# A change to a kernel

A Trainium2 kernel in Tile. Each change is traced through the code before it is run; then its result is given, and at the end why.

## The inputs

From the reference program:

~~~python
D_MODEL = 1024
BATCH = 1
SEQ = 128
DEPTH = 2
DEC_BATCH = 1
DEC_SEQ = 512
PAST_LEN = 128
GRID_W = 64
EPS = 1e-6
CHUNK = 64
SHORT_CONV = 3
N_EVEN = (DEPTH + 1) // 2
N_ODD = DEPTH // 2
HY_W = D_MODEL // 2
HY_ORDER = 2
HY_EMB = 33
HY_BANDS = (HY_EMB - 1) // 2
HY_FILTER_HIDDEN = 64
HY_TARGET = 1e-2
HY_FAST = 0.3
HY_SLOW = 1.5
M_HEADS = 4
M_DH = (D_MODEL // 2) // M_HEADS
M_W = M_HEADS * M_DH
EV_CONV = 3 * HY_W + 2 * M_W
EV_PROJ = EV_CONV + 2 * M_W + 4 * M_HEADS
EV_OUT_IN = HY_W + M_W
SSD_INNER = 2 * D_MODEL
SSD_HEADDIM = 64
SSD_HEADS = SSD_INNER // SSD_HEADDIM
SSD_GROUPS = 8
SSD_HPG = SSD_HEADS // SSD_GROUPS
SSD_STATE = 128
SSD_CONV_DIM = SSD_INNER + 2 * SSD_GROUPS * SSD_STATE
OD_PROJ = SSD_INNER + SSD_CONV_DIM + 2 * SSD_HEADS
FFN_HIDDEN = -(-8 * D_MODEL // (3 * 256)) * 256
kernel_name = "hybrid_hyena_mlstm_ssd_prefix_diffusion_step"
~~~

The reference program's inputs, by name, type and shape:

~~~text
x_prompt: float32 [1, 128, 1024]
x_sample: float32 [1, 512, 1024]
state_mlstm_C: float32 [1, 1, 2, 4, 128, 128]
state_mlstm_n: float32 [1, 1, 2, 4, 128]
state_mlstm_m: float32 [1, 1, 2, 4]
state_ssd: float32 [1, 1, 2, 32, 64, 128]
c: float32 [1, 1024]
c_ctx: float32 [1024]
mod_w: float32 [2, 1024, 6144]
mod_b: float32 [2, 6144]
norm1_g: float32 [2, 1024]
norm2_g: float32 [2, 1024]
ffn_w1: float32 [2, 1024, 2816]
ffn_w3: float32 [2, 1024, 2816]
ffn_w2: float32 [2, 2816, 1024]
final_g: float32 [1024]
ev_in_w: float32 [1, 1024, 3600]
ev_conv_w: float32 [1, 3, 2560]
ev_conv_b: float32 [1, 2560]
hy_w1: float32 [1, 33, 64]
hy_b1: float32 [1, 64]
hy_w2: float32 [1, 64, 64]
hy_b2: float32 [1, 64]
hy_w3: float32 [1, 64, 2048]
hy_freq: float32 [1, 64]
hy_bias: float32 [1, 2, 512]
m_gate_b: float32 [1, 16]
m_norm_g: float32 [1, 512]
ev_out_w: float32 [1, 1024, 1024]
od_in_w: float32 [1, 1024, 6208]
od_conv_w: float32 [1, 3, 4096]
od_conv_b: float32 [1, 4096]
ssd_dt_bias: float32 [1, 2, 32]
ssd_A_log: float32 [1, 2, 32]
ssd_D: float32 [1, 32]
ssd_norm_g: float32 [1, 2048]
od_out_w: float32 [1, 2048, 1024]
~~~

## The kernel

This version passes the check below. Parts that the changes do not touch are left out, as marked.

~~~python
from contextlib import nullcontext
import numpy as np
import concourse.bass as bass
import concourse.tile as tile
from concourse import mybir
F32 = mybir.dt.float32
F32R = mybir.dt.float32r
BF16 = mybir.dt.bfloat16
AF = mybir.ActivationFunctionType
ALU = mybir.AluOpType
T = 640
NC = 128
TA = 384
SEGS = ((0, 128), (128, 384), (384, 640))
GRP = ((0, 384), (384, 640))
CLS = ((0, 128, 0), (128, 640, 1))
LAG = 3
HT = 1
# ... lines 19 to 34 stand in the diff
NF = 7
NR = 8
PS = dict(mm=4, aux=3, md=1)
PM = dict(mm=3, aux=5)
HB = 10
# ... lines 40 to 42 left out
PD = "md"
PI = "md"
# ... lines 45 to 57 left out
def units(tiles):
# ... lines 59 to 68 left out
def layout(P):
    P = {k: np.asarray(v) for k, v in P.items()}
    A = {}
# ... lines 72 to 81 left out
    modb = np.repeat(P["mod_b"].reshape(2, 6, 8, 128).transpose(3, 0, 1, 2)[..., None], 2, -1)
    g = np.stack([P["norm1_g"][0], P["norm2_g"][0], P["norm1_g"][1], P["norm2_g"][1], P["final_g"]])
    ng = np.repeat(g.reshape(5, 8, 128).transpose(2, 0, 1)[..., None], 2, -1)
# ... lines 85 to 140 left out
    A["evw"] = units(np.concatenate([weight_tiles(wg), wt[16:20], wt[12:16], wo, wt[EV_ORDER]], 0))
# ... lines 142 to 236 left out
    A.update(selq=selq, selv=selv, onq=onq, onv=onv, dmask=dm, ind=ind, gm=gm)
class Kern:
    def __init__(self, tc, I, O):
        self.tc, self.nc, self.I, self.O = tc, tc.nc, I, O
    def build(self):
        tc = self.tc
        with tc.tile_pool(name="const", bufs=1) as cp, \
             tc.tile_pool(name="w", bufs=1) as wp, \
             tc.tile_pool(name="hbuf", bufs=1) as hp, \
             tc.tile_pool(name="tmp", bufs=1) as tp, \
             tc.tile_pool(name="dram", bufs=1, space=bass.MemoryType.DRAM) as dp:
# ... lines 248 to 250 left out
            rp = tc.tile_pool(name="root", bufs=1, side="right", reuse_waits="tile")
# ... lines 252 to 254 left out
            with self.psum("o", mm=3, aux=3, md=2):
                last = self.odd()
# ... lines 257 to 263 left out
    class PsumPhase:
        def __init__(self, k, name):
            self.k, self.pool = k, k.tc.tile_pool(name="ps" + name, bufs=1, space=bass.MemoryType.PSUM,
# ... lines 267 to 271 left out
    def tick(self, n=1):
        for _ in range(n):
            while self.bg:
                try:
                    next(self.bg[0])
# ... lines 277 to 282 left out
    def even(self):
        nc, tc, I = self.nc, self.tc, self.I
        right = dict(bufs=1, side="right", reuse_waits="tile")
        cvp = tc.tile_pool(name="cv", bufs=1, reuse_waits="tile")
        self.cv = cvp.__enter__()
        with tc.tile_pool(name="mat", **right) as matp:
            with tc.tile_pool(name="qkv", **right) as vp:
# ... lines 290 to 314 stand in the diff
                    self.tick(99)
                    self.settle()
                with self.psum("m", **PM), tc.tile_pool(name="ml", **right) as mp:
                    self.mlstm(mp)
                    self.z = [None] * 4
                    self.hyena_in(get, range(HB), "mm")
                    self.tick(99)
            with self.psum("h", fw=4, iv=3, md=1), tc.tile_pool(name="hy", **right) as yp:
# ... lines 323 to 328 left out
                self.get = self.stream(I["evow"], NE)
                n, m, Y = 0, HB, {}
                for i, step in enumerate(HS.split()):
                    if i == MD:
                        self.bg.append(self.mod(1, HM, yp, 2))
                    if step[0] == "h":
                        self.hyena_in(get, range(m, m + int(step[1])), "iv")
                        m += int(step[1])
                    elif step[0] == "x":
# ... lines 338 to 346 left out
                    else:
                        o, half = int(step[1]), int(step[2])
# ... lines 349 to 386 left out
    def load_mats(self, p, after=None):
        nc, I = self.nc, self.I
        if after is not None:
# ... lines 390 to 397 left out
    def load_inv(self, p, m, after=None):
        nc, I = self.nc, self.I
        if after is not None:
            nc.gpsimd.tensor_copy(m[:, :, 0, 0:1], after.unsqueeze(1).to_broadcast([128, 8, 1]))
# ... lines 402 to 405 left out
        self.invc = p.tile([128, 2, 2, 132], F32R, name="invc")
        nc.gpsimd.dma_start(self.invc, I["invc"])
        self.fix = p.tile([128, 258], F32R, name="fix")
        nc.gpsimd.dma_start(self.fix, I["fix"])
# ... lines 410 to 419 stand in the diff
        c2 = float(np.float32(2 * np.pi - c1))
# ... lines 421 to 427 stand in the diff
        nc.gpsimd.tensor_copy(c[:, 0:1], after)
        nc.sync.dma_start(c, self.I["hyc"])
        self.fl = dict(delta=c[:, 0:512], negt=c[:, 512:524], sgn=c[:, 524:525])
        w = p.tile([128, 2048], F32R, name="hyw3")
        for i in range(4):
            cs = slice(512 * i, 512 * i + 512)
            r = self.t(p, (128, 512), ("kw0", "kw1", "ksum", "win")[i])
            nc.gpsimd.tensor_copy(r[:, 0:1], after)
            nc.sync.dma_start(r, self.I["hyw3"][:, cs])
            nc.scalar.activation(w[:, cs], r, AF.Copy)
            nc.vector.tensor_tensor(w[64:128, cs], r[64:128], w[64:128, cs].bitcast(F32), op=ALU.subtract)
        self.fl["hyw3"] = w
    def sines(self, p, a, b):
        nc = self.nc
        w2, hv = b[:, 0:64], b[:, 64:67]
        fb = p.tile([64, 2], F32, name="hyfb")
        nc.vector.tensor_scalar(fb, hv[:, 1:3], hv[:, 0:1], None, op0=ALU.mult)
        h2, h2l = (p.tile([128, 1536], F32R, name=n) for n in ("h2", "h2l"))
# ... lines 446 to 460 stand in the diff
            cs = slice(512 * i, 512 * i + 512)
# ... lines 462 to 469 stand in the diff
        self.kd = self.dp.tile([2, 4, 128, 2, 512], F32, name="kd")
        self.kdc = self.dp.tile([2, 2, 128, 512], F32, name="kdc")
        tt, pool, add, sub = nc.vector.tensor_tensor, nc.gpsimd.tensor_tensor, ALU.add, ALU.subtract
        fl = lambda v: v.rearrange("p a b -> p (a b)")
        for o, half in [(o, h) for o in range(2) for h in range(2)]:
            acc = self.t(p, (128, 2, 256), "kacc", 1)
            parts_ = []
            for ut in range(2):
                s, d = self.windowed(p, h2, o, half, [F * 256 + ut * 128 for F in range(4)],
                                     [F * 2 + ut for F in range(4)], acc, ut == 0)
                f = self.t(p, (128, 4, 256), "kb", 6)
# ... lines 481 to 484 left out
                H = self.t(p, (128, 4, 256), "kb", 6, F32R)
                L = self.t(p, (128, 4, 256), "kb", 6, F32R)
                self.split(fl(f), fl(H), fl(L))
                parts_.append((H, L))
                yield
            self.hy_norm(acc, 0, o, half, 128)
            for q in range(4):
                ps = self.ps("aux")
                for f in range(2):
                    for ut in range(2):
                        H, L = parts_[ut]
                        mh, ml = (self.fwd[q, s][:, ut, 128 * f:128 * f + 128] for s in range(2))
                        o_ = ps[:, 256 * f:256 * f + 256]
# ... lines 498 to 511 left out
            H = self.t(p, (128, 2, 256), "kb", 6, F32R)
            L = self.t(p, (128, 2, 256), "kb", 6, F32R)
            self.split(fl(f), fl(H), fl(L))
            ps = self.ps("aux")
            for q in range(2):
                o_ = ps[:, 256 * q:256 * q + 256]
# ... lines 518 to 525 left out
    def windowed(self, p, h2, o, half, c0, tcol, acc, first):
# ... lines 527 to 529 left out
        for j in range(2):
            win = self.t(p, (128, 2, 256), "win", 1)
            ps = self.ps("aux")
            for i in range(2):
                F = 2 * j + i
                nc.scalar.activation(win[:, i], f_["delta"][:, 256 * half:256 * half + 256], AF.Exp,
                                     scale=f_["negt"][:, tcol[F]:tcol[F] + 1])
                w = j * 1024 + o * 512 + 256 * half
                o_, cs, ws = ps[:, 256 * i:256 * i + 256], slice(c0[F], c0[F] + 128), slice(w, w + 256)
# ... lines 539 to 554 left out
        ps = self.ps("aux")
# ... lines 556 to 561 left out
    def shifts(self, pool, p, scale=1.0, bias=0.0):
# ... lines 563 to 565 left out
    def conv(self, p, y, w, raw=None):
        nc = self.nc
        U = self.U[self.nconv % len(self.U)]
        self.nconv += 1
        src = ((1, 0, p[0][:, 0:128]), (130, 128, p[0][:, 128:384]), (386, 384, p[1][:, 0:256]))
# ... lines 571 to 583 left out
    def hy_forward(self, p, half, o):
        nc = self.nc
        fl = lambda v: v.rearrange("p a b -> p (a b)")
        pa, pd, pc = self.ps("fw"), self.ps("fw"), self.ps("fw")
# ... lines 588 to 605 left out
        src = {"a": (aH, aL), "d": (dH, dL)}
        Y = {}
        for par in range(2):
            C, S = self.ps("fw"), self.ps("fw")
            for ps, q, (H, L) in ((C, 2 * par, src["ad"[par]]), (S, 2 * par + 1, src["da"[par]])):
                for f in range(2):
                    o_ = ps[:, 256 * f:256 * f + 256]
# ... lines 613 to 621 left out
            if half:
                slots = [self.hb(x, 2 * par + i, 512) for i in range(2) for x in "HL"]
            else:
                slots = [self.t(p, (128, 512), f"Y{par}{i}", 1, F32R) for i in range(4)]
            Y["re", par], Y["im", par] = slots[0:2], slots[2:4]
            self.spectral(p, C, S, kC, kS, 512, 256 if par == 0 else 0, slots)
        C = self.ps("fw")
        for q in range(2):
            o_ = C[:, 256 * q:256 * q + 256]
# ... lines 631 to 636 left out
        slots = [self.t(p, (128, 256), f"Yc{i}", 2, F32R) for i in range(4)]
# ... lines 638 to 640 left out
    def hy_inverse(self, p, half, o, Y):
        nc = self.nc
        for ci in range(2):
            ct = 2 * half + ci
            cs = slice(128 * ci, 128 * ci + 128)
            z, gate = self.z[ct], self.t(p, (128, 641), "gate", 1)
            nc.sync.dma_start(gate, self.cvd[4 * (o + 1) + ct])
            pv, pvc = (self.hnorm[:, s, o, ct:ct + 1] for s in range(2))
            U, V = self.ps("iv"), self.ps("iv")
# ... lines 650 to 661 left out
            for q, nm in enumerate(("re", "im")):
                H, L = Y[nm, 2]
                nc.tensor.matmul(Uc[:, 0:132], H[:, cs], self.invc[:, 0, q], start=q == 0, stop=False)
                nc.tensor.matmul(Uc[:, 0:132], L[:, cs], self.invc[:, 0, q], start=False, stop=False)
                nc.tensor.matmul(Uc[:, 0:132], H[:, cs], self.invc[:, 1, q], start=False, stop=q == 1)
            us = self.t(p, (128, 390), "us", 1)
            nc.scalar.activation(us[:, 0:258], U[:, 0:258], AF.Copy, scale=pv)
            nc.scalar.activation(us[:, 258:390], Uc[:, 0:132], AF.Copy, scale=pvc)
            y = self.t(p, (128, 641), "hyy", 1)
            stt, add, sub = nc.vector.scalar_tensor_tensor, ALU.add, ALU.subtract
# ... lines 672 to 678 left out
            nc.gpsimd.tensor_tensor(z, z, gate, op=ALU.mult)
    def spectral(self, p, C, S, kC, kS, n, fix, out):
# ... lines 681 to 684 left out
        nc.vector.tensor_tensor(t2, S, kS, op=ALU.mult)
        nc.vector.tensor_tensor(t3, C, kS, op=ALU.mult)
        nc.vector.tensor_tensor(t4, S, kC, op=ALU.mult)
        nc.gpsimd.tensor_tensor(t3, t3, t4, op=ALU.add)
        if fix:
            nc.vector.tensor_tensor(t3[0:1, 0:fix], t1[0:1, 0:fix], t2[0:1, 0:fix], op=ALU.add)
# ... lines 691 to 704 stand in the diff
        self.mlstm_gates(p, G1)
        for b in range(8):
            if b == 4:
                self.values(p)
                self.q4 = self.t(p, (128, 4, T), "q4")
            y = self.t(self.cv, (128, 641), "stage", 2)
            self.conv(self.block(get, (1 + b) * 8, self.hH, self.hL) if b else pk, y, self.evcw[:, (16 + b if b < 4 else 8 + b)])
            if b == WB:
                self.mlstm_weights(p)
            o = (self.k4 if b < 4 else self.q4)[:, b % 4]
            for s, e, q in ((0, 128, 0), (128, 640, 1)):
                nc.scalar.activation(o[:, s:e], y[:, s + q:e + q], AF.Tanh)
                nc.vector.scalar_tensor_tensor(o[:, s:e], o[:, s:e], 1.0, y[:, s + q:e + q],
                                               op0=ALU.add, op1=ALU.mult)
            next(self.filt, None)
        for h in range(4):
            pr = self.block(get, (9 + h) * 8, self.hH, self.hL)
            y = self.t(self.cv, (128, 641), "stage", 2)
            for g, (s, e) in enumerate(GRP):
                nc.scalar.activation(y[:, s:e], pr[g], AF.Tanh, scale=0.5)
            nc.vector.tensor_scalar(y[:, 0:T], y[:, 0:T], 1.0, self.mng[:, h:h + 1], op0=ALU.add, op1=ALU.mult)
            nc.scalar.dma_start(self.od[h], y[:, 0:640])
            next(self.filt, None)
    def values(self, p):
        nc, I = self.nc, self.I
        self.v4 = [p.tile([128, 4, 129], F32, name=f"v4{c}") for c in range(5)]
        for half in range(2):
            w = [self.unit_split(I["wv"][half, ku]) for ku in range(2)]
            for t in range(5):
# ... lines 734 to 736 left out
                for k in range(8):
                    h, l = (v[:, (k % 4) * 256:(k % 4) * 256 + 256] for v in w[k // 4])
                    nc.tensor.matmul(ps, self.hH[k][:, ts], h, start=k == 0, stop=False)
                    nc.tensor.matmul(ps, self.hL[k][:, ts], h, start=False, stop=False)
                    nc.tensor.matmul(ps, self.hH[k][:, ts], l, start=False, stop=k == 7)
                nc.scalar.activation(self.v4[t][:, 2 * half:2 * half + 2, 0:128],
                                     ps.rearrange("p (h e) -> p h e", h=2), AF.Copy)
                if t % 2 == 0:
                    next(self.filt, None)
# ... lines 746 to 757 left out
            nc.vector.scalar_tensor_tensor(q, q, c[k], x, op0=ALU.add, op1=ALU.mult)
        nc.vector.scalar_tensor_tensor(q, q, c[0], s, op0=ALU.add, op1=ALU.mult)
        return q
    def mlstm_gates(self, p, G1):
        nc, I = self.nc, self.I
# ... lines 763 to 768 stand in the diff
        nc.sync.dma_start(mrst, I["mrst"][0:64])
        e, *l1 = (w[64:128, i] for i in range(4))
        nc.scalar.activation(e, G1[64:128], AF.Abs)
        nc.scalar.activation(e, e, AF.Exp, scale=-1.0)
        l1 = self.log1p(l1, e)
        stt(LF, G1[64:128], 0.0, l1, op0=ALU.min, op1=ALU.subtract)
        MM = self.t(p, (128, T), "rb")
# ... lines 776 to 781 left out
        for d, r in ((0, slice(0, 4)), (1, slice(32, 36))):
# ... lines 783 to 787 left out
        nc.vector.tensor_tensor(u, G1[0:64], B, op=ALU.subtract)
        nc.vector.tensor_tensor(MN[64:128], B, M, op=ALU.subtract)
# ... lines 790 to 814 left out
    def mlstm_weights(self, p):
        nc, I = self.nc, self.I
# ... lines 817 to 833 left out
        nc.scalar.activation(em, pm[:, 0:320].rearrange("p (c d x) -> p c d x", d=2, x=32)[:, :, :, 0:4], AF.Exp,
                             scale=-1.0)
        self.ml = M, MN, MP, UL, sel, wa, em
    def mlstm(self, p):
        nc, I = self.nc, self.I
        stt = nc.vector.scalar_tensor_tensor
        k4, q4, v4 = self.k4, self.q4, self.v4
# ... lines 841 to 845 left out
        fr = self.t(p, (128, T), "xm")
# ... lines 847 to 868 left out
            ps = self.ps("aux")
# ... lines 870 to 874 left out
        C = {}
# ... lines 876 to 887 left out
                ps = self.ps("aux")
# ... lines 889 to 910 left out
            ps = self.ps("aux")
# ... lines 912 to 914 left out
        later, self.hs = [], []
        for c in range(5):
# ... lines 917 to 921 left out
                g = self.ps("aux")
                nc.tensor.matmul(g, UR[d][:, cs], t.rearrange("p h t -> p (h t)"), start=True, stop=src is XR)
                return g
            S = self.ps("aux")
# ... lines 926 to 928 left out
            for d in range(2):
# ... lines 930 to 932 left out
                W = self.t(p, (128, 512), "r", NR)
# ... lines 934 to 937 left out
                if c:
                    g = exponents(XR, d)
                    W = self.t(p, (128, 512), "r", NR)
# ... lines 941 to 949 left out
                    ps = self.ps("aux")
# ... lines 951 to 971 left out
    def odd(self):
        nc, tc, I = self.nc, self.tc, self.I
        right = dict(bufs=1, side="right", reuse_waits="tile")
# ... lines 975 to 978 left out
        with tc.tile_pool(name="yz", **right) as zp:
# ... lines 980 to 983 left out
            with tc.tile_pool(name="gate", **right) as self.gp:
                with tc.tile_pool(name="ssd", **right) as sp:
# ... lines 986 to 992 left out
    def od_out(self, acc, ng, gates):
        nc, tc, I = self.nc, self.tc, self.I
        right = dict(bufs=1, side="right", reuse_waits="tile")
        g1 = self.modA[1, 2]
        with tc.tile_pool(name="yk", **right) as kp, tc.tile_pool(name="nrmo", **right) as self.nq:
# ... lines 998 to 1031 left out
    def open_x(self, src):
        self.xp = self.tc.tile_pool(name="xres", bufs=1, reuse_waits="tile")
# ... lines 1034 to 1037 left out
    def load_x(self, src, after=None):
# ... lines 1039 to 1042 left out
    def ssd(self, p, acc):
        nc, I = self.nc, self.I
        stt = nc.vector.scalar_tensor_tensor
        get = self.stream(I["odw"], NPL)
# ... lines 1047 to 1065 left out
        for g in range(8):
            if g % 4 == 0:
                LT, RV, R = self.ssd_rows(p, k, QT, VT, g // 4)
# ... lines 1069 to 1110 left out
        v, ab, e, rst = q[0:4]
# ... lines 1112 to 1114 left out
        sh = self.shifts(p, pr, 1.0, k["dtv"][:, 0:1])
# ... lines 1116 to 1118 left out
        nc.scalar.activation(e, ab, AF.Exp, scale=-1.0)
# ... lines 1120 to 1143 left out
        ps = self.ps("aux")
# ... lines 1145 to 1152 left out
        ps = self.ps("aux")
# ... lines 1154 to 1164 left out
    def ssd_rows(self, p, k, QT, VT, s):
        nc = self.nc
        LT = []
        RV = self.t(p, (128, T), "RV", 1, F32R)
# ... lines 1169 to 1177 left out
                ps = self.ps("aux")
# ... lines 1179 to 1189 left out
    def ssd_group(self, p, k, g, cv, LT, RV, R, idb, mkb):
        nc, I = self.nc, self.I
# ... lines 1192 to 1206 left out
        S = {}
        s0 = self.t(p, (128, 2, 256), "S0", 1)
        nc.scalar.dma_start(s0, I["sS0"][g])
        S[0, 1], S[1, 4] = s0[:, 0], s0[:, 1]
# ... lines 1211 to 1214 left out
            ps = self.ps("aux")
# ... lines 1216 to 1224 left out
        E, W, EA = {}, {}, {}
# ... lines 1226 to 1238 left out
            ps = self.ps("aux")[:, 0:256]
# ... lines 1240 to 1252 left out
            ps = self.ps("aux")
# ... lines 1254 to 1275 left out
            pi = self.ps("aux")
# ... lines 1277 to 1296 left out
    def ps(self, tag="mm"):
        if tag == "ab":
            self.flip = not self.flip
            tag = ("mm", "aux")[self.flip]
        return self.pp.tile([128, 512], F32, name=tag, tag=tag, bufs=self.psb[tag])
    def hb(self, x, k, n=T):
        return self.t(self.hp, (128, 644), f"h{x}{k}", 1, F32R)[:, 0:n]
    def t(self, pool, shape, tag, bufs=1, dt=F32):
        return pool.tile(list(shape), dt, name=tag, tag=tag, bufs=bufs)
    def consts(self, p):
        nc, cp, I = self.nc, self.cp, self.I
        cond = self.t(self.tp, (128, 256), "modev")
        nc.sync.dma_start(cond.rearrange("p (k c) -> p k c", k=8), I["cond"])
        self.ones = cp.tile([128, 128], F32, name="ones")
        nc.vector.memset(self.ones, 1.0)
# ... lines 1312 to 1314 left out
        b = cp.tile([64, 67], F32, name="hyb")
        nc.sync.dma_start(b, I["hyb"])
        self.x = [self.t(self.hp, (128, 644), f"hL{d}")[:, 0:T] for d in range(8)]
        for d in range(8):
            nc.sync.dma_start(self.x[d], I["x"][:, d, :])
        cst = cp.tile([128, 493], F32, name="cst")
        nc.sync.dma_start(cst, I["cst"])
        self.ident = cst[:, 0:128]
        self.ng, self.modb, self.gateb, self.mng, self.evcw, self.hyb = (
# ... lines 1324 to 1327 left out
        self.scond = self.t(self.tp, (128, 256), "scond")
        nc.scalar.activation(self.scond, cond, AF.Silu)
        return a, b, [q4[:, 3 * T:4 * T], self.t(p, (128, T), "gates")]
    def raw_unit(self, src, n=1024):
# ... lines 1332 to 1385 stand in the diff
        def load(i):
            r = self.t(pool, (128, 1024), "modr", G)
            if after is not None and i < G - 1:
                nc.gpsimd.tensor_copy(r[:, 0:1], after)
            nc.sync.dma_start(r, self.I["modw"][6 * l + which[i // 8] - 2, i % 8])
            rs.append(r)
        for i in range(G):
            load(i)
        for i in range(n):
            self.open = i % 8 >= G
            yield
# ... lines 1397 to 1399 left out
            ps = ps if k0 else self.ps("md")
            for k in reversed(range(k0, k1)):
                r = rs.pop()
                for j in range(4):
                    with self.tc.high_priority() if k < k1 - 1 or j else nullcontext():
                        nc.tensor.matmul(ps[32 * j:32 * j + 32, 0:256], self.scond[:, 32 * k:32 * k + 32],
                                         r[:, 256 * j:256 * j + 256], start=k == G - 1, stop=k == 8 - G)
            for j in range(i + 1, min(i + 1 + G, n)):
                load(j)
# ... lines 1409 to 1411 left out
            ev = self.t(self.tp, (128, 256), "modev", 1)
            nc.scalar.activation(ev, ps[:, 0:256], AF.Copy)
            pt = self.ps("md")
# ... lines 1415 to 1417 left out
            src = pt[:, 0:256].rearrange("p (h j c) -> p j h c", h=2, j=4)
# ... lines 1419 to 1437 left out
        self.rb = self.rstd_from(accs, 1.0 / 1024, bits, wide)
        yield
    def rstd_from(self, accs, scale, bits=False, wide=False):
        *_, rb = self.rstd_steps(accs, scale, bits, wide)
        return rb
    def rstd_steps(self, accs, scale, bits, wide=False):
        nc = self.nc
        tag = "md" if self.psb["md"] > 1 else "mm"
        pc = self.ps(tag)
        for b in range(5):
            for i, a in enumerate(accs):
                nc.tensor.matmul(pc[:, b:b + 1], a[:, 128 * b:128 * b + 128], self.ones[:, 0:1],
                                 start=i == 0, stop=i == len(accs) - 1)
        r = self.t(self.nq, (128, 5), "rst", 2)
        ri = self.t(self.nq, (128, 5), "rsti", 2)
        v = self.t(self.nq, (128, 5), "rstv", 2)
        if bits:
            nc.vector.tensor_copy(v, pc[:, 0:5])
            self.rsqrt_bits(ri, v, scale, r)
        else:
            self.rsqrt(ri, pc[:, 0:5], scale, v, r)
        dg = accs[-1]
        rb = self.t(self.rp or self.nq, (128, T + 4 * wide), "rb", 1)
        parts_ = ((0, 320, 2), (320, T, 4)) if wide else ((0, T, 0),)
        if wide:
            for c in (0, 322):
                nc.gpsimd.memset(rb[:, c:c + 2], 1.0)
        yield
        for s, e in GRP:
            b0, b1 = s // 128, e // 128
            out = self.ps(tag)
            nc.vector.tensor_tensor(dg[:, s:e].rearrange("p (b t) -> p b t", t=128),
                                    self.ident.unsqueeze(1).to_broadcast([128, b1 - b0, 128]),
                                    ri[:, b0:b1].unsqueeze(2).to_broadcast([128, b1 - b0, 128]), op=ALU.mult)
            for b in range(b0, b1):
                nc.tensor.matmul(out[:, 128 * b - s:128 * b - s + 128], self.ones, dg[:, 128 * b:128 * b + 128],
                                 start=True, stop=True)
            for a, b, o in parts_:
                a, b = max(a, s), min(b, e)
                if a < b:
                    nc.scalar.activation(rb[:, a + o:b + o], out[:, a - s:b - s], AF.Copy)
        yield rb
    def rsqrt(self, out, ms, scale, v, t):
        nc = self.nc
        nc.vector.tensor_scalar(v, ms, scale, 1e-6, op0=ALU.mult, op1=ALU.add)
# ... lines 1483 to 1488 left out
    def rsqrt_bits(self, out, ms, scale, t):
        nc = self.nc
        I32 = mybir.dt.int32
        nc.vector.tensor_scalar(ms, ms, scale, 1e-6, op0=ALU.mult, op1=ALU.add)
        nc.vector.tensor_scalar(out.bitcast(I32), ms.bitcast(I32), -0.5, float(0x5F3759DF), op0=ALU.mult, op1=ALU.add)
        for _ in range(3):
# ... lines 1495 to 1539 stand in the diff
            u = i // 8
# ... lines 1541 to 1547 stand in the diff
        return get
    def block(self, get, i0, rh, rl, tag="mm"):
        return self.blocks(get, [(i0, tag)], rh, rl)[0]
    def blocks(self, get, which, rh, rl, ks=None):
        nc = self.nc
        n, T_ = len(rh), rh[0].shape[-1]
        P = [(self.ps(tag)[:, 0:384], self.ps(tag)[:, 0:T_ - 384]) for _, tag in which]
        for k0, k1 in ks or ((0, n),):
            for (i0, _), (pA, pB) in zip(which, P):
                for k in range(k0, k1):
                    h, lo = get(i0 + k)
                    f, l = k == 0, k == n - 1
                    if k == 4 and self.mid:
                        self.tick()
                    nc.tensor.matmul(pA, h, rh[k][:, 0:384], start=f, stop=False)
                    nc.tensor.matmul(pB, h, rh[k][:, 384:T_], start=f, stop=False)
                    nc.tensor.matmul(pA, h, rl[k][:, 0:384], start=False, stop=False)
                    nc.tensor.matmul(pB, h, rl[k][:, 384:T_], start=False, stop=False)
                    nc.tensor.matmul(pA, lo, rh[k][:, 0:384], start=False, stop=l)
                    nc.tensor.matmul(pB, lo, rh[k][:, 384:T_], start=False, stop=l)
        self.tick()
        return P
    def ffn(self, l, last):
        nc = self.nc
        g2 = self.modA[l, 5]
        right = dict(bufs=1, side="right", reuse_waits="tile")
        with self.tc.tile_pool(name=f"hT{l}", **right) as hq, self.tc.tile_pool(name=f"fw{l}", **right) as wq:
            with self.tc.tile_pool(name=f"ffn{l}", **right) as fp:
# ... lines 1576 to 1578 left out
                if l == 0:
                    raw = self.raw_h(fp, self.modA[1, 1], self.modA[1, 0])
# ... lines 1581 to 1587 left out
    def raw_h(self, p, A, sh):
# ... lines 1589 to 1591 left out
        self.hH, self.hL = [], []
        for d in range(8):
            H, L = [self.hb(x, (d + 4) % 8, 642) for x in "HL"]
# ... lines 1595 to 1606 left out
    def norm_quads(self, hq, fp, A, sh, last):
        nc = self.nc
        X = {}
        N = 322
        vec, sub = nc.vector.tensor_tensor, ALU.subtract
        def parts_of(n, p, nms, tag):
            H, L = (self.t(p, (128, n), f"h{x}{tag}", 1, F32R) for x in "HL")
# ... lines 1614 to 1659 left out
    def run_units(self, l, p, wq, X, g):
        I = self.I
        U, T4, last, right = {}, [], [], {}
        hid = lambda j: HiddenTile(self, p, wq, I["w13"][l, j], X, j, j == 0)
        units = [hid(0)]
# ... lines 1665 to 1670 left out
        for step in PREP:
# ... lines 1672 to 1701 left out
        H, L = [self.hb(x, u.j - 18) for x in "HL"]
# ... lines 1703 to 1706 left out
    def hidden_parts(self, p, wq, units, i, U, T4, last):
# ... lines 1708 to 1710 left out
        N = 320
# ... lines 1712 to 1714 left out
        pool, sub, add = self.nc.gpsimd.tensor_tensor, ALU.subtract, ALU.add
# ... lines 1716 to 1728 left out
        hb = lambda i: [self.hb(x, i) for x in "HL"]
# ... lines 1730 to 1763 left out
    def finish(self, p, wq, uH, uL, g2):
# ... lines 1765 to 1767 left out
        W = []
# ... lines 1769 to 1811 left out
        pc = self.ps("ab")
# ... lines 1813 to 1817 left out
        r, ri, v = (w[:, 8 * i:8 * i + n] for i in range(3))
        self.rsqrt(ri, pc[:, 0:n], 1.0 / 1024, v, r)
        dg = accs[-1]
# ... lines 1821 to 1827 left out
        rb = self.t(self.nq, (128, 644), "nt0", 2)[:, 0:e - s]
# ... lines 1829 to 1840 left out
    def load(self):
        self.r = [self.k.raw_unit(self.src[i], 2 * self.n) for i in range(2)]
    def pair(self, where):
        pool, tag, bufs = where
        h, lo = (self.k.t(pool, (128, 1024), "wg" if tag == "g" else "w" + x + tag, bufs, F32R) for x in ("hi", "lo"))
# ... lines 1846 to 1870 left out
        h, lo = (self.k.t(self.p, (128, 512), "w" + x + "e", 1, F32R)[:, 0:self.n] for x in ("hi", "lo"))
# ... lines 1872 to 1874 left out
        self.A, self.C, self.D = [self.k.ps("ab")[:, 0:self.N] for _ in range(3)]
    def product(self, i, bank=None, first=None, ks=None):
        if i == 0 and bank is None:
            self.banks()
        if bank is None:
            bank, first = {1: self.D, 5: self.C, 2: self.C}.get(i, self.A), i in (0, 5, 1)
        a, b = OPERANDS[i]
        for k in ks or range(self.K):
            h, lo = (v[:, 128 * k:128 * k + 128] for v in self.W[a])
            xh, xl = self.X[b, k]
            for j, (w, x) in enumerate(((h, xh), (h, xl), (lo, xh))):
                self.k.nc.tensor.matmul(bank, w, x, start=first and k == j == 0, stop=k == self.K - 1 and j == 2,
                                        skip_group_check=not first)
# ... lines 1888 to 1890 left out
        self.k, self.p, self.src, self.X, self.e, self.g, self.W = k, p, src, U, e, g, {}
# ... lines 1892 to 1922 left out
        self.k, self.p, self.src, self.X, self.j, self.first, self.W = k, p, src, X, j, first, {}
# ... lines 1924 to 1932 left out
        vec, pool, add, mul = nc.vector.tensor_tensor, nc.gpsimd.tensor_tensor, ALU.add, ALU.mult
# ... lines 1934 to 1936 left out
        A, C, D = self.A, self.C, self.D
        E, F = [self.k.ps("ab")[:, 0:self.N] for _ in range(2)]
        for ks in ((0,), (1,), (2,), (3,)):
# ... lines 1940 to 1949 left out
        vec(self.u3, self.u3, A, op=add)
# ... lines 1951 to 1959 left out
        vec, pool, add, mul = nc.vector.tensor_tensor, nc.gpsimd.tensor_tensor, ALU.add, ALU.mult
# ... lines 1961 to 1985 left out
        stt, add, mul = nc.vector.scalar_tensor_tensor, ALU.add, ALU.mult
# ... lines 1987 to 1999 left out
    A = layout(inputs)
    nc = bacc.Bacc("TRN2", target_bir_lowering=False, num_devices=1, dynamic_dma_scratch_size=4096)
    I = {k: nc.dram_tensor("in_" + k, v.shape, mybir.dt.from_np(v.dtype), kind="ExternalInput").ap()
         for k, v in A.items()}
# ... lines 2004 to 2014 left out
~~~

## The check

Each version is built for the chip and then run in the instruction-level simulator with its race detector on. The run must end, and the outputs must be finite and agree with the reference within bounds. A version can fail by a data race, a semaphore race, a deadlock, NaN or inf, wrong values, a read of memory that it has not written, or a refusal by the build. The simulator fills memory that was never written with NaN and refuses most reads of bytes that still belong to an earlier tile. Tile gives a tile its slot at its first write; tiles of one tag take their slots in the order in which the code first writes them, while other ready work may be reordered; a deadlock over slots is found when the kernel is built.

## Change 1, to the kernel above

~~~diff
--- before.py
+++ after.py
@@ -19,16 +19,11 @@
 HS = "f00 f01 h2 x e2 i00 i01 f10 f11 e3 i10 e3 i11"
 HM = (0, 1, 2)
 WT = ("wraw", "whi", "wlo", "wraw", "whi", "wlo", "wraw")
-RA = (0, 1, 2, 3)
 LM = 7
-START = 'sssmmrmmmrmmmmmrgsssmmmmmmmmmmr'
-G0 = 4
 AV = (True, True)
 KT = 2
 WB = 5
 TP = (2, 4, 6)
-XP = (4, 5, 6, 7)
-LP = (1, 3, 5, 7)
 NPL = 12
 XG = (range(7), (1, 3))
 DS = (0, 1)
@@ -290,25 +285,15 @@
                 with self.psum("s", **PS), tc.tile_pool(name="filt", **right) as fp:
                     a, b, sq = self.consts(vp)
                     self.nq = vp
-                    m = self.mod_0([(self.wp, t, 4 if t == "wraw" else 2) for t in WT] +
-                                   [(fp, "kb", 6)] * 6 + [(fp, "modr", 4)] * 3)
-                    gens = dict(m=m, s=self.sines(fp, a, b), r=self.norm_0(sq))
-                    next(m)
-                    get = self.stream(I["evw"])
-                    with tc.manual_schedule(engines={mybir.EngineType.PE}):
-                        for c in START:
-                            if c == "g":
-                                get(0), get(8)
-                            else:
-                                next(gens[c])
-                    h2 = self.h2
-                    self.filter_loads(fp, self.mu[:, 0:1])
+                    with tc.manual_schedule():
+                        get, pr, pk, h2 = self.start(vp, fp, a, b, sq)
+                    self.filter_loads(fp, self.hL[LM].bitcast(F32)[:, 0:1])
                     self.load_mats(matp, self.hL[LM].bitcast(F32)[:, 0:1])
                     self.filt = self.filter(fp, h2)
                     self.bg.append(self.mod(0, (2, 3, 4, 5), fp, 4, self.mu[:, 0:1]))
                     self.conv_pads(self.cv, 1)
                     self.mid = True
-                    self.mlstm_in(vp, get)
+                    self.mlstm_in(vp, get, pr, pk)
                     self.mid = False
                     for _ in self.filt:
                         pass
@@ -410,10 +395,11 @@
     def split(self, src, h, lo, eng=None):
         self.nc.scalar.activation(h, src, AF.Copy)
         (eng or self.nc.vector).tensor_tensor(lo, src, h.bitcast(F32), op=ALU.subtract)
-    def sine(self, a, b, ps, fr, fb):
+    def sine_steps(self, a, b, ps, fr, fb):
         nc = self.nc
         magic = float(1.5 * 2 ** 23)
         nc.scalar.activation(a, ps, AF.Identity, scale=fr, bias=fb)
+        yield
         nc.vector.tensor_scalar(b, a, float(1 / (2 * np.pi)), magic, op0=ALU.mult, op1=ALU.add)
         nc.vector.tensor_scalar(b, b, magic, None, op0=ALU.subtract)
         c1 = 6.28125
@@ -421,7 +407,9 @@
         nc.vector.scalar_tensor_tensor(a, b, -c1, a, op0=ALU.mult, op1=ALU.add)
         nc.vector.scalar_tensor_tensor(a, b, -c2, a, op0=ALU.mult, op1=ALU.add)
         nc.vector.tensor_scalar(a, a, 3.1415925, -3.1415925, op0=ALU.min, op1=ALU.max)
+        yield
         nc.scalar.activation(a, a, AF.Sin)
+        yield
     def filter_loads(self, p, after):
         nc = self.nc
         c = p.tile([128, 525], F32, name="hyc")
@@ -446,15 +434,15 @@
         nc.gpsimd.memset(h2l[64:128].bitcast(F32), 0.0)
         uv = [[self.t(p, (64, 512), t, KT if t == "kst" else 1) for t in ts]
               for ts in (("win", "kw0"), ("ksum", "kw1"), ("kst", "kst"))]
-        for i, (u, v) in enumerate(uv):
+        def third(i, u, v):
             ps = self.ps("aux")
             nc.tensor.matmul(ps[0:64, :], a[:, 0:64], a[:, 64 + 512 * i:576 + 512 * i], start=True, stop=True)
-            self.sine(u, v, ps[0:64, :], hv[:, 0:1], fb[:, 0:1])
             yield
-        for i, (u, v) in enumerate(uv):
+            yield from self.sine_steps(u, v, ps[0:64, :], hv[:, 0:1], fb[:, 0:1])
             ps = self.ps("aux")
             nc.tensor.matmul(ps[0:64, :], w2, u, start=True, stop=True)
-            self.sine(u, v, ps[0:64, :], hv[:, 0:1], fb[:, 1:2])
+            yield
+            yield from self.sine_steps(u, v, ps[0:64, :], hv[:, 0:1], fb[:, 1:2])
             for c in (768, 1408, 1472):
                 if c // 512 == i:
                     nc.vector.memset(u[:, c % 512:c % 512 + 1], 0.0)
@@ -462,8 +450,8 @@
             for j in range(2):
                 nc.scalar.activation(h2[64 * j:64 * j + 64, cs], u, AF.Copy)
             nc.vector.tensor_tensor(h2l[0:64, cs], u, h2[0:64, cs].bitcast(F32), op=ALU.subtract)
-            self.h2 = h2, h2l
             yield
+        return (h2, h2l), [third(i, u, v) for i, (u, v) in enumerate(uv)]
     def filter(self, p, h2):
         nc, f_ = self.nc, self.fl
         self.hnorm = self.cp.tile([128, 2, 2, 4], F32, name="hnorm")
@@ -691,14 +679,13 @@
         nc.gpsimd.tensor_tensor(t1, t1, t2, op=ALU.subtract)
         self.split(t1, out[0], out[1])
         self.split(t3, out[2], out[3])
-    def mlstm_in(self, p, get):
+    def mlstm_in(self, p, get, pr, pk):
         nc, I = self.nc, self.I
         self.od = self.dp.tile([4, 128, T], F32, name="od")
         self.cvd = {}
         self.k4 = self.t(self.cv, (128, 4, T), "k4")
         for v in (self.evcw[:, 12:20], self.mng):
             nc.vector.tensor_scalar(v, v, 0.5, None, op0=ALU.mult)
-        pr, pk = self.blocks(get, ((0, "mm"), (8, "mm")), self.hH, self.hL, ((0, 4), (4, 8)))
         G1 = self.t(p, (128, T), "gates")
         for g, (s, e) in enumerate(GRP):
             nc.scalar.activation(G1[:, s:e], pr[g], AF.Identity, bias=self.gateb)
@@ -763,6 +750,7 @@
         stt = nc.vector.scalar_tensor_tensor
         w = self.t(p, (128, 4, T), "q4")
         c = p.tile([128, 7], F32, name="mlc")
+        nc.gpsimd.tensor_copy(c[:, 0:1], self.hL[LM].bitcast(F32)[:, 0:1])
         nc.sync.dma_start(c, I["mlc"])
         m0c, d0, sel = c[:, 0:1], c[:, 1:5], c[:, 5:7]
         mrst, LF, B, u = (w[0:64, i] for i in range(4))
@@ -1332,54 +1320,6 @@
         r = self.t(self.wp, (128, 1024), "wraw", 4)[:, 0:n]
         self.nc.sync.dma_start(r, src)
         return r
-    def mod_0(self, slots):
-        nc = self.nc
-        ms = {v: self.cp.tile([128, 8, 2], F32, name=f"mod0_{v}") for v in (0, 1)}
-        self.modA[0, 0], self.modA[0, 1] = ms[0], ms[1]
-        rs = []
-        def load(n, gate=None):
-            for _ in range(n):
-                i = len(rs)
-                p, tag, bufs = slots[i]
-                r = self.t(p, (128, 1024), tag, bufs)
-                if gate is not None and i < 15:
-                    nc.gpsimd.tensor_copy(r[:, 0:1], gate)
-                nc.sync.dma_start(r, self.I["mod0"][i // 8, 1 - i // 4 % 2, i % 4])
-                rs.append(r)
-        load(8)
-        def turn(half, v, ps, ev):
-            hs = slice(4 * half, 4 * half + 4)
-            pt = self.ps()
-            nc.tensor.transpose(pt[:, 0:128], ev, self.ident)
-            nc.vector.tensor_tensor(ms[v][:, hs], pt[:, 0:128].rearrange("p (j c) -> p j c", j=4)[:, :, 0:2],
-                                    self.modb[:, 0, v, hs], op=ALU.add)
-            if v:
-                nc.vector.scalar_tensor_tensor(ms[v][:, hs], ms[v][:, hs], 1.0, self.ng[:, 0, hs],
-                                               op0=ALU.add, op1=ALU.mult)
-        yield
-        for half in range(2):
-            if half:
-                load(8, rs[G0][:, 0:1])
-            last = None
-            for v in (1, 0):
-                ps = self.ps()
-                for k in range(8):
-                    r = rs[8 * half + 4 * (1 - v) + k // 2]
-                    for j in range(4):
-                        o = 512 * (k % 2) + 128 * j
-                        nc.tensor.matmul(ps[32 * j:32 * j + 32, 0:128], self.scond[:, 32 * k:32 * k + 32],
-                                         r[:, o:o + 128], start=k == 0, stop=k == 7)
-                    if k % 2:
-                        yield
-                    if k == 1 and last:
-                        turn(half, *last)
-                        yield
-                ev = self.t(self.tp, (128, 256), "modev", 1)[:, 0:128]
-                nc.scalar.activation(ev, ps[:, 0:128], AF.Copy)
-                last = v, ps, ev
-            turn(half, *last)
-            self.mu = r
-            yield
     def mod(self, l, which, pool, G, after=None):
         nc = self.nc
         n, rs = 8 * len(which), []
@@ -1495,45 +1435,178 @@
             nc.vector.scalar_tensor_tensor(t, out, -0.5, out, op0=ALU.mult, op1=ALU.mult)
             nc.vector.tensor_tensor(t, t, ms, op=ALU.mult)
             nc.vector.scalar_tensor_tensor(out, t, 1.5, out, op0=ALU.add, op1=ALU.mult)
-    def norm_0(self, more):
+    def start(self, p, fp, a, b, more):
         nc = self.nc
         k4 = self.t(self.cv, (128, 4, T), "k4")
-        sq = [k4[:, i] for i in range(4)] + [self.t(self.cv, (128, 641), "stage", 2)[:, 0:T] for _ in range(2)]
-        sq += more
-        for d in range(8):
+        sq = [k4[:, i] for i in range(4)] + [self.t(self.cv, (128, 641), "stage", 2)[:, 0:T] for _ in range(2)] + more
+        ms = {v: self.cp.tile([128, 8, 2], F32, name=f"mod0_{v}") for v in (0, 1)}
+        self.modA[0, 0], self.modA[0, 1] = ms[0], ms[1]
+        slots = [(self.wp, t, 4 if t == "wraw" else 2) for t in WT] + [(fp, "kb", 6)] * 6 + [(fp, "modr", 4)] * 3
+        rs = []
+        def load(n):
+            for _ in range(n):
+                i = len(rs)
+                q, tag, bufs = slots[i]
+                r = self.t(q, (128, 1024), tag, bufs)
+                nc.sync.dma_start(r, self.I["mod0"][i // 8, 1 - i // 4 % 2, i % 4])
+                rs.append(r)
+        banks = {}
+        def mods(half, v, units):
+            for u in units:
+                if u == 0:
+                    banks[v] = self.ps("aux")
+                r = rs[8 * half + 4 * (1 - v) + u]
+                for k in (2 * u, 2 * u + 1):
+                    for j in range(4):
+                        o = 512 * (k % 2) + 128 * j
+                        nc.tensor.matmul(banks[v][32 * j:32 * j + 32, 0:128], self.scond[:, 32 * k:32 * k + 32],
+                                         r[:, o:o + 128], start=k == 0, stop=k == 7)
+        def evac(v):
+            ev = self.t(self.tp, (128, 256), "modev", 1)[:, 0:128]
+            nc.scalar.activation(ev, banks[v][:, 0:128], AF.Copy)
+            return ev
+        def turn(half, v, ev):
+            hs = slice(4 * half, 4 * half + 4)
+            pt = self.ps("aux")
+            nc.tensor.transpose(pt[:, 0:128], ev, self.ident)
+            nc.vector.tensor_tensor(ms[v][:, hs], pt[:, 0:128].rearrange("p (j c) -> p j c", j=4)[:, :, 0:2],
+                                    self.modb[:, 0, v, hs], op=ALU.add)
+            if v:
+                nc.vector.scalar_tensor_tensor(ms[v][:, hs], ms[v][:, hs], 1.0, self.ng[:, 0, hs],
+                                               op0=ALU.add, op1=ALU.mult)
+        h2, S = self.sines(fp, a, b)
+        load(8)
+        r, ri, v = [self.t(p, (128, 5), n, 1) for n in ("rst", "rsti", "rstv")]
+        nc.vector.memset(r, 0.0)
+        pc = self.ps("md")
+        nc.tensor.matmul(pc[:, 0:5], self.ones, r, start=True, stop=False)
+        def square(d):
             nc.scalar.activation(sq[d], self.x[d], AF.Square)
-        for i, (a, b) in enumerate(((0, 1), (2, 3), (4, 5), (0, 2), (6, 7), (4, 6), (0, 4))):
-            (nc.gpsimd if i in RA else nc.vector).tensor_tensor(sq[a], sq[a], sq[b], op=ALU.add)
-        rb = self.rstd_steps(sq[:1], 1.0 / 1024, True)
-        next(rb)
-        yield
-        rb = next(rb)
-        for d in range(8):
-            (nc.gpsimd if d in XP else nc.vector).tensor_tensor(self.x[d], self.x[d], rb, op=ALU.mult)
-        yield
+            for c in range(5):
+                nc.tensor.matmul(pc[:, c:c + 1], sq[d][:, 128 * c:128 * c + 128], self.ones[:, 0:1],
+                                 start=False, stop=d == 7 and c == 4)
+        def step(i, n=1):
+            for _ in range(n):
+                next(S[i])
+        for i in range(3):
+            step(i)
+        step(0)
+        square(0)
+        step(0)
+        square(1)
+        step(1)
+        square(2)
+        step(1)
+        square(3)
+        step(2)
+        square(4)
+        step(2)
+        for d in (5, 6, 7):
+            square(d)
+        for i in range(3):
+            step(i)
+        nc.vector.tensor_copy(v, pc[:, 0:5])
+        self.rsqrt_bits(ri, v, 1.0 / 1024, r)
+        mods(0, 1, range(4))
+        ev = evac(1)
+        rb, dg = self.t(p, (128, T), "rb", 1), sq[7]
+        outs = []
+        for s, e in GRP:
+            b0, b1 = s // 128, e // 128
+            nc.vector.tensor_tensor(dg[:, s:e].rearrange("p (b t) -> p b t", t=128),
+                                    self.ident.unsqueeze(1).to_broadcast([128, b1 - b0, 128]),
+                                    ri[:, b0:b1].unsqueeze(2).to_broadcast([128, b1 - b0, 128]), op=ALU.mult)
+            out = self.ps()
+            for c in range(b0, b1):
+                nc.tensor.matmul(out[:, 128 * c - s:128 * c - s + 128], self.ones, dg[:, 128 * c:128 * c + 128],
+                                 start=True, stop=True)
+            nc.scalar.activation(rb[:, s:e], out[:, 0:e - s], AF.Copy)
+        turn(0, 1, ev)
+        for i in range(3):
+            step(i)
+        mods(0, 0, range(4))
+        get = self.stream(self.I["evw"], 0, [self.raw_unit(self.I["evw"][u].rearrange("p k c -> p (k c)")) for u in (0, 1)])
+        load(8)
+        def root(d):
+            nc.vector.tensor_tensor(self.x[d], self.x[d], rb, op=ALU.mult)
+        for d in range(2):
+            root(d)
+        step(0)
+        ev = evac(0)
+        turn(0, 0, ev)
+        get(0)
+        step(1)
         A, sh = self.modA[0, 1], self.modA[0, 0]
-        self.hH, self.hL = [], []
-        for d in range(8):
-            hH, hL = self.hb("H", d), self.hb("L", d)
-            tt = self.t(self.cv, (128, 641), "stage", 2)[:, 0:T]
+        self.hH, self.hL, tts = [self.hb("H", d) for d in range(8)], [], {}
+        def scaled(d):
+            tts[d] = tt = self.t(self.cv, (128, 641), "stage", 2)[:, 0:T]
             for s, e, c in CLS:
-                a, b = A[:, d, c:c + 1], sh[:, d, c:c + 1]
+                a_, b_ = A[:, d, c:c + 1], sh[:, d, c:c + 1]
                 if d in TP:
-                    nc.scalar.activation(tt[:, s:e], self.x[d][:, s:e], AF.Identity, scale=a, bias=b)
+                    nc.scalar.activation(tt[:, s:e], self.x[d][:, s:e], AF.Identity, scale=a_, bias=b_)
                 else:
-                    nc.vector.tensor_scalar(tt[:, s:e], self.x[d][:, s:e], a, b, op0=ALU.mult, op1=ALU.add)
-            nc.scalar.activation(hH, tt, AF.Copy)
-            (nc.gpsimd if d in LP else nc.vector).tensor_tensor(hL, tt, hH.bitcast(F32), op=ALU.subtract)
-            self.hH.append(hH)
+                    nc.vector.tensor_scalar(tt[:, s:e], self.x[d][:, s:e], a_, b_, op0=ALU.mult, op1=ALU.add)
+            nc.scalar.activation(self.hH[d], tt, AF.Copy)
+        def low(d):
+            hL = self.hb("L", d)
+            nc.vector.tensor_tensor(hL, tts[d], self.hH[d].bitcast(F32), op=ALU.subtract)
             self.hL.append(hL)
-            if d % 4 == 3:
-                yield
-    def unit_split(self, src, eng=None):
-        r = self.raw_unit(src.rearrange("p k c -> p (k c)"))
+        scaled(0)
+        scaled(1)
+        root(2)
+        low(0)
+        root(3)
+        scaled(2)
+        low(1)
+        scaled(3)
+        get(8)
+        step(2)
+        low(2)
+        low(3)
+        for d in range(4, 8):
+            root(d)
+        P = [(self.ps()[:, 0:TA], self.ps()[:, 0:T - TA]) for _ in range(2)]
+        def product(i, ks):
+            for k in ks:
+                h, lo = get(8 * i + k)
+                for w, x in ((h, self.hH), (h, self.hL), (lo, self.hH)):
+                    for o_, cs in zip(P[i], GRP):
+                        f, l = k == 0 and w is h and x is self.hH, k == 7 and w is lo
+                        nc.tensor.matmul(o_, w, x[k][:, cs[0]:cs[1]], start=f, stop=l)
+        product(0, range(4))
+        mods(1, 1, range(4))
+        ev = evac(1)
+        step(0)
+        turn(1, 1, ev)
+        product(1, range(4))
+        mods(1, 0, range(4))
+        ev = evac(0)
+        turn(1, 0, ev)
+        scaled(4)
+        scaled(5)
+        low(4)
+        scaled(6)
+        low(5)
+        scaled(7)
+        low(6)
+        low(7)
+        for i in range(2):
+            product(i, range(4, 8))
+        step(0)
+        step(1)
+        step(1)
+        step(2)
+        step(2)
+        for i in range(3):
+            step(i)
+        self.mu = rs[-1]
+        return get, P[0], P[1], h2
+    def unit_split(self, src, eng=None, r=None):
+        r = r or self.raw_unit(src.rearrange("p k c -> p (k c)"))
         h, lo = [self.t(self.wp, (128, 1024), f"w{x}", 2, F32R) for x in ("hi", "lo")]
         self.split(r, h, lo, eng)
         return h, lo
-    def stream(self, src, pool=0):
+    def stream(self, src, pool=0, raw=()):
         nc = self.nc
         have = {}
         def get(i):
@@ -1541,7 +1614,7 @@
             if u not in have:
                 if len(have) > 1:
                     del have[min(have)]
-                have[u] = self.unit_split(src[u], nc.gpsimd if u < pool else None)
+                have[u] = self.unit_split(src[u], nc.gpsimd if u < pool else None, raw[u] if u < len(raw) else None)
             h, lo = have[u]
             j = (i % 8) * 128
             return h[:, j:j + 128], lo[:, j:j + 128]
~~~

### Trace

1. Hunks in order.
 - Constants `RA`, `START`, `G0`, `XP`, `LP` go; `WT`, `TP`, `LM` stay.
 - `even`: `tc.manual_schedule()` for all engines wraps `self.start(...)`. `filter_loads` is gated by `hL[7]` instead of `mu`, and `mlstm_in` receives `pr`, `pk`.
 - `sine` becomes the generator `sine_steps`, with three yields.
 - `sines` returns `(h2, h2l)` and three generators; they use PSUM tag `aux` and tags `win/kw0/ksum/kw1/kst`.
 - `mlstm_in` drops its first `blocks` call.
 - `mlstm_gates` adds a Pool copy into `c[:, 0:1]`.
 - `mod_0` and `norm_0` go. `start` does their work: PSUM `md` for `pc`, `aux` for modulation, `mm` for root rows and products; SBUF `stage`, `modev`, `wraw/whi/wlo`, `kb`, `modr`, `rst*`, `rb`.
 - `unit_split` and `stream` accept preloaded raw tiles.

2. Generator trips. Each `third` gives: 1 first matmul, 2 Identity, 3 range reduction, 4 Sin, 5 second matmul, 6 Identity, 7 reduction, 8 Sin, 9 copies to `h2`/`h2l`. A tenth `next` would raise StopIteration. S[0] is stepped by: the opening loop (1), two `step(0)` (2, 3), loop (4), loop (5), `step(0)` before `evac(0)` (6), `step(0)` after `evac(1)` (7), `step(0)` (8), final loop (9). S[1] and S[2] reach 5 likewise, take 6 after `get(0)` and `get(8)`, take 7 and 8 in the pairs near the end, and 9 in the final loop. Nine each: `h2` is complete and nothing overruns.

3. The sum of squares. `nc.vector.memset(r, 0.0)` writes all five columns, then `matmul(pc[:, 0:5], self.ones, r, start=True, stop=False)` writes zeros. Forty one-column matmuls follow with `start=False`. Does a column lose its sum? The Trainium skill's PSUM page says a first matmul clears the bits of the whole bank and sets them for its own columns, and later ones add where the bit is set. Columns 0 to 4 all have bits set by the opening matmul and no second start occurs, so all eight `d` add up. A start per column at `d == 0` would also have been harmful only across interleaving; it is not used.
 The stop flag falls on `d == 7 and c == 4` only. The same page says the stop flag has no effect on hardware. Whether the group check (`skip_group_check` exists elsewhere) tracks the bank or each column is not printed. One opening matmul covers every later output and the last closes the group, which suits a check by bank. A residual doubt stays.
 `tensor_copy(v, pc[:, 0:5])` follows, and `rsqrt_bits(ri, v, 1.0 / 1024, r)` matches `(out, ms, scale, t)`. Values equal the former tree sum up to rounding.

4. Modulation tiles. `slots` has 7+6+3 = 16 entries. rs0, rs3, rs6 are `wraw`; rs1, rs4 `whi`; rs2, rs5 `wlo`; rs7 to rs12 `kb` (6); rs13 to rs15 `modr`. `mods(0, 1)` reads rs0..3, `mods(0, 0)` rs4..7, `mods(1, 1)` rs8..11, `mods(1, 0)` rs12..15, as the removed index did. Raw unit 0 takes the fourth `wraw`; unit 1 needs rs0, whose last reader `mods(0, 1)` precedes. `get(0)` writes `whi/wlo` over rs1/rs2, also done; `get(8)` over rs4/rs5, after `mods(0, 0)`. All these waits point backwards in the code.

5. `aux`, three banks, by first write. a0..a2: trips 1. a3: `mods(0, 1)`, after a0 is read in trip 2. a4: transpose in `turn(0, 1)`. a5, a6, a7: trips 5, after a2's read, `evac(1)` and the turn's DVE reads. a8: `mods(0, 0, range(4))`. At this point a5, a6 and a7 are all unread: their Identity activations are trips 6, written later in the code. Is this a deadlock?
 PE stops at a8 until one of them is released. Scalar's next work is `step(0)`, trip 6, reading a5, whose matmul precedes a8 on PE. Scalar has finished the two `rb` copies before it, and they depend only on earlier PE and DVE work. DVE's roots of d 0 and 1 need `rb` only. So Scalar reaches trip 6 without a8, a5 is freed, and a8 starts. `evac(0)` stands after `step(0)` on Scalar; reversed, it would have been a cycle.
 This closes if the manual order is held per engine. The old call's `engines={mybir.EngineType.PE}` shows that the order is kept by engine; a single global order would make the build find a deadlock here. No printed line settles the default further.

6. a9, transpose in `turn(0, 0)`: a8's bank after `evac(0)`. In the second case PE waits for trip 6 of S[1], which on Scalar follows the `get(0)` copy. That copy needs the raw DMA, and `whi` over rs1, both independent of a9. No cycle. Trip 6 of S[2] follows the `get(8)` copy, needing rs4 and raw unit 1, also earlier. a10 to a13 (`mods(1, ·)`, turns) come after all trips 6, and trips 7 to 9 take no bank.

7. `modev`, one slot: each `evac` is followed by its `turn` before the next `evac`. `stage`, two slots: sq[4], sq[5], then `tts`. `scaled(2)` needs `tts[0]`, whose last reader `low(0)` precedes; `scaled(3)` follows `low(1)`; `scaled(4)`, `scaled(5)` follow `low(2)`, `low(3)`; `scaled(6)` follows `low(4)`; `scaled(7)` follows `low(5)`. All hold.

8. `hL{d}` shares its slot with `x[d]`. `low(d)` writes it after `scaled(d)`, the last reader of `x[d]`; all squares and roots come before. `self.hL` is appended 0 to 7 in order, so `self.hL[LM]` is valid afterwards. Half 1 columns of `A` and `sh` are written by `turn(1, 1)` and `turn(1, 0)` before `scaled(4)`; half 0 before `scaled(0)`.

9. Products. Two `mm` banks serve `out`, read by Scalar into `rb`; the four banks of `P` follow. For i = 0, k = 0: start only for `w is h and x is self.hH`, once per bank; k = 7 with `lo` stops. Three products per k, output widths 384 and 256, as before. `product(0, range(4))` needs hH/hL 0 to 3, ready; k 4 to 7 run after `low(7)`. `get` hits both cached units, so nothing is evicted. The four banks stay held until `mlstm_in` reads them, as with `blocks`.

10. Raw argument: `r = r or self.raw_unit(...)` asks for the truth of an access pattern; an object, or one with length 128, is true. Were it false, it would only load again.

11. New gates. Pool copies from `hL[7].bitcast(F32)` into `c`, all SBUF, then the DMA overwrites `c`; Tile orders both. `self.mu = rs[-1]` is rs15 as before, so `mod`'s gates are unchanged. The lost `blocks` call drops ticks, yet `self.tick(99)` still drains the background. `rst`, `rsti`, `rstv` now use one slot each, with no growth. The later `q4`, `k4`, `gates` tiles wait for `start`'s readers.

12. No wrong index, stale slot or unordered access appears. The riskiest new access is a8 in `mods(0, 0)`, closed by `step(0)` standing before `ev = evac(0)`. A global manual order (D) and a column-wise group check (H) remain possible. The forecast is a pass.

Verdict before the run: it passes the check (chance of passing: 66 in 100).

### Result

The version passed the check.

## Why change 1 passed

A near version deadlocked:

~~~text
DeadlockException: Deadlock detected!
Tile rb_700 (needed by I-701, InstMemset from kernel.py::765) is waiting for a slot of tag 'rb' (without tag= or offset=, a tile's tag is its name) of pool 'qkv' (bufs=1); all of that tag's slots are held by rb_273.
Tile whi_336 (needed by I-338, InstActivation from kernel.py::397) is waiting for a slot of tag 'whi' (without tag= or offset=, a tile's tag is its name) of pool 'w' (bufs=2); all of that tag's slots are held by whi_139, whi_330.
[cut]
~~~

From that version to this one (the hunks that bear on the fault; 7 others are left out):

~~~diff
--- before.py
+++ after.py
@@ -1525,5 +1526,5 @@
             step(i)
         mods(0, 0, range(4))
-        get(0), get(8)
+        get = self.stream(self.I["evw"], 0, [self.raw_unit(self.I["evw"][u].rearrange("p k c -> p (k c)")) for u in (0, 1)])
         load(8)
         def root(d):
@@ -1534,4 +1535,5 @@
         ev = evac(0)
         turn(0, 0, ev)
+        get(0)
         step(1)
         A, sh = self.modA[0, 1], self.modA[0, 0]
@@ -1558,4 +1560,5 @@
         low(1)
         scaled(3)
+        get(8)
         step(2)
         low(2)
~~~

The easiest place to break is `mods(0, 0, range(4))`. `aux` has three banks, and all three hold the second sine matmuls, unread. PE therefore waits until Scalar runs `step(0)`, trip 6, which reads the first of them.

In this version no Scalar instruction that needs `mods(0, 0)` stands before that `step(0)`. `get(0)` comes after `turn(0, 0, ev)` and `get(8)` after `scaled(3)`. The stream line before `load(8)` issues only raw DMAs.

The near version had `get(0), get(8)` directly after `mods(0, 0, range(4))`. `whi` has two slots, first held by rs1 and rs4. `get(0)` takes rs1's, and `get(8)` needs rs4's, which is read by `mods(0, 0)`. Its Scalar copy in `split` then stood ahead of trip 6: copy waits for `mods(0, 0)`, which waits for an `aux` bank, which waits for trip 6, which waits behind the copy.

The message fits: `whi_336`, wanted by I-338, an InstActivation, is blocked by `whi_139` (likely rs4) and `whi_330` (likely unit 0). `rb_700` waiting on `rb_273` is likely a consequence, since the roots that read `rb` come later. The rule, that each engine keeps the written order under `manual_schedule()`, is inferred from code and message.

On a chip. No chip run of this version is shown, and a pass in the simulator leaves that open.

The trace in hindsight. Step 5 decided it: "Scalar's next work is step(0), trip 6" is the fact the near version lacks. Step 12 names only part of the guard: "closed by `step(0)` standing before `ev = evac(0)`" is not enough, for the near version has those lines in that order and deadlocked; the placing of `get(8)` after `step(0)` is also needed (`get(0)` takes rs1's and rs2's slots, which `mods(0, 0)` does not read). Step 4's "All these waits point backwards" is true but held there too. The nine trips, sixteen slots and a0 to a13 recount correctly. The pass settles the doubts on group checking (step 3) and global order (step 5). The start per column at `d == 0` that step 3 mentions would, by the Trainium skill's PSUM page, lose the first squares in columns 0 to 3, since the columns interleave in one bank (not run); this version's single opening matmul avoids it.

To carry over. When code is moved under a manual order, check for each instruction waiting on a slot whether the work releasing that slot needs, through a PSUM bank, an instruction placed later on the same engine. A wait that points backwards in the code is not enough.
